# A change to a kernel

A Trainium2 kernel in Tile. Each change is traced through the code before it is run; then its result is given, and at the end why.

## The inputs

From the reference program:

~~~python
D_MODEL = 2048
BATCH = 1
SEQ = 256
DEPTH = 2
DEC_BATCH = 8
DEC_SEQ = 4
PAST_LEN = 2048
PAGE_SIZE = 128
N_META = 16
CONV_K = 4
CHUNK = 64
MIX_W = D_MODEL
GROUP_W = MIX_W // 4
N_HEADS_GRP = 4
HEAD_V = GROUP_W // N_HEADS_GRP
DN_DK = HEAD_V
GLA_DK = HEAD_V // 2
RET_DK = HEAD_V // 2
GLA_RANK = 16
GLA_TAU = 16
LRU_BLOCKS = N_HEADS_GRP
LRU_C = 8
ROPE_BASE = 10000.0
EPS = 1e-6
DN_QKV_W = 3 * N_HEADS_GRP * DN_DK
IN_SIZES = (DN_QKV_W, N_HEADS_GRP, N_HEADS_GRP, GROUP_W,
            N_HEADS_GRP * GLA_DK, N_HEADS_GRP * GLA_DK, GROUP_W, GLA_RANK,
            N_HEADS_GRP * RET_DK, N_HEADS_GRP * RET_DK, GROUP_W, MIX_W)
IN_W = sum(IN_SIZES)
kernel_name = 'hymba_delta_lru_gla_retention_step'
~~~

The reference program's inputs, by name, type and shape:

~~~text
x_prompt: float32 [1, 256, 2048]
x_sample: float32 [8, 4, 2048]
state_delta: float32 [2, 8, 4, 128, 128]
state_delta_conv: float32 [2, 8, 3, 1536]
state_lru: float32 [2, 8, 512]
state_lru_conv: float32 [2, 8, 3, 512]
state_gla: float32 [2, 8, 4, 64, 128]
state_ret: float32 [2, 8, 4, 64, 128]
meta_tokens: float32 [16, 2048]
norm_w: float32 [2, 2048]
w_in: float32 [2, 2048, 6168]
conv_a: float32 [2, 4, 1536]
a_log: float32 [2, 4]
dt_bias: float32 [2, 4]
norm_a: float32 [2, 128]
conv_b: float32 [2, 4, 512]
conv_b_bias: float32 [2, 512]
lru_wa: float32 [2, 4, 128, 128]
lru_ba: float32 [2, 512]
lru_wx: float32 [2, 4, 128, 128]
lru_bx: float32 [2, 512]
lru_lambda: float32 [2, 512]
gla_w2: float32 [2, 16, 256]
gla_b2: float32 [2, 256]
norm_c: float32 [2, 128]
w_out: float32 [2, 2048, 2048]
final_norm: float32 [2048]
~~~

## The kernel

This version passes the check below. Parts that the changes do not touch are left out, as marked.

~~~python
import math
from contextlib import ExitStack
import numpy as np
import concourse.bass as bass
import concourse.tile as tile
from concourse import mybir
from concourse._compat import with_exitstack
F32 = mybir.dt.float32
F32R = mybir.dt.float32r
U8 = mybir.dt.uint8
AF = mybir.ActivationFunctionType
ALU = mybir.AluOpType
PSUM = bass.MemoryType.PSUM
DRAM = bass.MemoryType.DRAM
L = 2
T = 304
TP = 272
KT = 16
NM = 16
NIN = 49
CH = [(0, 128), (128, 128), (256, 48)]
LEVELS = [64, 32, 16, 8, 4, 2, 1]
LN = {64: 256, 32: 256, 16: 256, 8: 272, 4: 272, 2: 304, 1: 304}
MLEV = [16, 8, 4, 2, 1]
def tile_order():
    o = [("small", 0)]
    def mat(m):
        for p in range(2):
            o.extend([(m + "q", p), (m + "k", p), (m + "v", 2 * p), (m + "v", 2 * p + 1)])
    for p in range(2):
        for h in (2 * p, 2 * p + 1):
            o += [("conv", 4 + h), ("conv", h), ("conv", 8 + h)]
        if p == 0:
            o += [("conv", 12 + n) for n in range(4)]
            mat("g")
    mat("r")
    o += [("gate", i) for i in GATES]
    return o
KU = 4
HB = 5
RB = 5
NH = KT // KU
NW = 16
NN = 20
NS9 = 5
KEEP = 5
LATE = 19
RETIRE = 32
HOLD = 24
BACKLOG = 2
QUEUE = 3
MARGIN = 0.2
SLACK = 0.4
SLICED = ("levm", "cst", "par", "bufs", "cvo", "o", "xs")
BIG = ("xh", "xl", "xf")
FT = 4
PARTS = (slice(0, 1), slice(1, KU))
WARM = 10
LAG = 4
SMALL = 8
SERIAL = True
FREE = 1
LOADK = 2
POLL = 1
CSTU = 9
SPARE = 6
GATES = [4, 5, 6, 7, 0, 1, 8, 9, 10, 11, 12, 13, 14, 15, 2, 3]
ORDER = tile_order()
def columns(kind, i):
    if kind == "conv":
        return (128 * i if i < 12 else 1544 + 128 * (i - 12)), 128
    base = {"gq": 2056, "gk": 2312, "gv": 2568, "rq": 3096, "rk": 3352, "rv": 3608, "gate": 4120}[kind]
    return base + 128 * i, 128
PC = {}
_n = 0
for _l in range(L):
    for _k, _w in (("nw", 16), ("cva", 48), ("cvb", 16), ("cbb", 4), ("lba", 4), ("lbx", 4), ("lam", 4),
                   ("na", 1), ("nc", 1), ("glb", 2), ("al", 1), ("dtb", 1)):
        PC[_k, _l] = _n
        _n += _w
PC["fn"] = _n
NPAR = _n + 16
CC = {}
_n = 0
for _k, _w in (("id", 128), ("mask", 304), ("rm", 304), ("m8", 8), ("so", 96), ("st", 128), ("sm", 96), ("TS", 12), ("dec", 6), ("sgn", 1), ("hm", 1), ("hs", 2), ("m4", 4), ("um", 1), ("T4", 2)):
    CC[_k] = _n
    _n += _w
NCST = _n
def seq_of(c, j):
    if c < 2:
        return 0, j
    return (0, j) if j < 16 else (1 + (j - 16) // 4, (j - 16) % 4)
def slot(u, j):
    if j < 16:
        return 16 * u + j
    b, t = (j - 16) // 4, (j - 16) % 4
    return 32 + 32 * (b % 3) + 16 * u + 4 * (b // 3) + t
def constants():
    f = np.float32
    c = np.zeros((128, NCST), f)
    def put(name, a):
        c[:, CC[name]:CC[name] + a.shape[1]] = a
# ... lines 103 to 106 left out
    D = np.zeros((128, 4, T), f)
    FS = np.zeros((128, 2, T), f)
    TS = np.zeros((128, 3, 4), f)
    rm = np.ones((128, T), f)
    for ci, (c0, n) in enumerate(CH):
        for j in range(n):
# ... lines 113 to 119 left out
            for i in range(j, n):
                si, pi = seq_of(ci, i)
                if si != sj:
                    continue
                mask[j, c0 + i] = 0
                for h in range(4):
# ... lines 126 to 149 left out
    pos = np.concatenate([np.arange(TP), np.tile(2048 + np.arange(4), 8)]).astype(f)
# ... lines 151 to 180 left out
class Clocks:
    def __init__(self):
        self.t = dict.fromkeys("PAVGSD", 0.0)
        self.wrote, self.read, self.slot = {}, {}, {}
        self.turn = {}
        self.held = {"V": [], "G": []}
        self.ready = 0.0
        self.last = ""
    @property
    def pe(self):
        return self.t["P"]
    def key(self, ap):
        n = ap.tensor.name
        n = self.slot.get(n, n)
        if n.split("_")[0] in BIG:
            return n, ap.offset % (KT * T) // T
        return (n, ap.offset) if n.split("_")[0] in SLICED else n
    def seen(self, table, k, kind="-", late=0.0):
        end, by = table.get(k, (0.0, kind))
        return end + late if by == kind else end + 0.1
    def free(self, ap):
        k = self.key(ap)
        return max(self.seen(self.wrote, k), self.seen(self.read, k))
    def settled(self, ap):
        return self.seen(self.wrote, self.key(ap)) + SLACK <= self.pe
    def op(self, kind, cost, outs, ins, pair=False):
        outs, ins = [self.key(x) for x in outs], [self.key(x) for x in ins]
        own = kind if kind not in "SG" else ""
        late = 0.12 if kind == "G" else 0.0
        start = max([self.t[kind]] + [self.seen(self.wrote, k, kind if kind == "G" else own, late) for k in ins] +
                    [self.seen(self.wrote, k, kind) for k in outs if kind != "S" or self.wrote.get(k, "  ")[1] != "S"] +
                    [self.seen(self.read, k, own) for k in outs])
        if pair:
# ... lines 214 to 216 left out
            self.held[kind] = self.held[kind][-7:] + [(start, start + cost)]
        if kind == "P" and cost < 0.2 and outs[0][:4] == "main" and self.last != "main":
            cost += 0.06
        if kind == "P":
# ... lines 221 to 233 left out
def size(ap):
    n = 1
    for s in ap.shape[1:]:
        n *= s
    return n
# ... lines 239 to 255 left out
class Engine:
    def __init__(self, real, kind, clocks):
        self.real, self.kind, self.clocks = real, kind, clocks
    def __getattr__(self, name):
        f = getattr(self.real, name)
        def call(*a, **k):
            r = f(*a, **k)
            aps = [x for x in a if hasattr(x, "tensor")]
            out = k["out"] if "out" in k else aps.pop(0)
            ins = aps + [v for q, v in k.items() if q != "out" and hasattr(v, "tensor")]
            cols = None if self.kind == "P" else sum(size(x) == 1 for x in ins)
            if self.kind == "P" and ins[0].dtype == F32R:
                cols = 1
            wide = [x for x in ins if size(x) > 1 and x.tensor.name.split("_")[0] not in ("main", "d", "e")]
            self.clocks.op(self.kind, price(self.kind, name, size(out), out, cols), [out], ins,
                           self.kind in "VG" and len(wide) > 1)
            return r
        return call
class Threads:
    def __init__(self, clocks):
        self.live, self.clocks = [], clocks
    def add(self, g, first=False, tag=None):
        t = [g, self.clocks.ready, tag]
        self.live.insert(0, t) if first else self.live.append(t)
    def poll(self, slack=BACKLOG):
        c = self.clocks
        for t in list(self.live):
            if t[1] > c.pe or max(c.t["A"], c.t["V"]) > c.pe + slack or not self.banks(t[2]):
                continue
            c.ready = 0.0
            try:
                next(t[0])
                t[1] = c.ready
            except StopIteration:
                self.live.remove(t)
    def banks(self, tag):
        c = self.clocks
        return tag is None or all(max(c.seen(c.wrote, k), c.seen(c.read, k)) <= c.pe for k in
                                  (f"{tag}{(c.turn.get(tag, -1) + 1 + i) % 3}" for i in range(FREE)))
    def vacant(self, tag, n):
        c = self.clocks
        while not all(max(c.seen(c.wrote, k), c.seen(c.read, k)) <= c.pe for k in
                      (f"{tag}{(c.turn.get(tag, -1) + 1 + i) % 3}" for i in range(n))):
            yield
    def idle(self):
        self.clocks.t["P"] += 0.2
        self.poll()
@with_exitstack
def trunk(ctx: ExitStack, tc: tile.TileContext, I, O):
    nc = tc.nc
    clk = Clocks()
    pe, act, dve, pool, sp = (Engine(e, k, clk) for e, k in ((nc.tensor, "P"), (nc.scalar, "A"), (nc.vector, "V"),
                                                             (nc.gpsimd, "G"), (nc.sync, "S")))
    mul, add, sub = ALU.mult, ALU.add, ALU.subtract
    table = [None]
    SETS = {AF.Exp: ("natural_log_exp_and_others",), AF.Ln: ("natural_log_exp_and_others",),
            AF.Silu: ("silu_and_others",), AF.Sigmoid: ("sigmoid_and_others",),
            AF.Tanh: ("sigmoid_and_others", "silu_and_others")}
    def tables(func):
        want = SETS.get(func)
        if want and table[0] not in want:
            nc.scalar.preload_act_table_set(want[0])
            clk.t["A"] += 1.3
            table[0] = want[0]
    def activ(out, in_, func, **kw):
        tables(func)
        act.activation(out, in_, func, **kw)
    def store(out, in_):
        r = clk.ready
        sp.dma_start(out=out, in_=in_)
        clk.ready = r
    def put(out, in_):
        r = clk.ready
        while clk.t["S"] > clk.pe + QUEUE:
            clk.ready = 0.0
            yield
        clk.ready = max(clk.ready, r)
        store(out, in_)
    def settled(*bs):
        while not all(clk.settled(b) for b in bs):
            yield
    one = ctx.enter_context(tc.tile_pool(name="one", bufs=1))
    wp = ctx.enter_context(tc.tile_pool(name="wp", bufs=3))
    two = ctx.enter_context(tc.tile_pool(name="two", bufs=2))
    pm = ctx.enter_context(tc.tile_pool(name="pm", bufs=2, space=PSUM))
    pb = ctx.enter_context(tc.tile_pool(name="pb", bufs=3, space=PSUM))
    dr = ctx.enter_context(tc.tile_pool(name="dr", bufs=1, space=DRAM))
    ctx.enter_context(tc.manual_schedule())
    cst = one.tile([128, NCST], F32, name="cst")
    par = one.tile([128, NPAR], F32, name="par")
    levm = one.tile([128, len(MLEV), 88], U8, name="levm")
    ones = one.tile([128, 128], F32, name="ones")
    onesr = one.tile([128, 128], F32R, name="onesr")
    eps = one.tile([128, 4], F32, name="eps")
    def C(name, a=0, n=1):
        return cst[:, CC[name] + a:CC[name] + a + n]
    def PA(name, l, a=0, n=1):
        k = PC[name, l] if (name, l) in PC else PC[name]
        return par[:, k + a:k + a + n]
    ident = C("id", 0, 128)
    xh = one.tile([128, KT, T], F32R, name="xh", tag="xh")
    xl = one.tile([128, KT, T], F32R, name="xl")
    rstd = one.tile([128, T], F32, name="rstd")
    ssq = one.tile([128, T], F32, name="ssq")
    bufs = one.tile([128, 16, 24], F32, name="bufs")
    cvo = one.tile([128, 16, 27], F32, name="cvo")
    lst = one.tile([128, L, 4, 8], F32, name="lst")
    lso = one.tile([128, 4, 9], F32, name="lso")
    col = one.tile([128, 4, 3, 4], F32, name="col")
    coef = one.tile([128, 1], F32, name="coef")
    nlam = one.tile([128, 8], F32, name="nlam")
    glP = {}
    zk = [one.tile([128, 320], F32, name=f"zk{i}") for i in range(2)]
    zq = [one.tile([128, 2, 152], F32, name=f"zq{i}") for i in range(2)]
    lx = {k: one.tile([128, 288], F32, name=f"lx{k}") for k in "dgr"}
    tails = {k: one.tile([16, 128], F32, name=f"ktb{k}") for k in "gr"}
    els = one.tile([128, 12], F32, name="els")
    diag = one.tile([128, 6], F32, name="diag")
    o_dram = dr.tile([128, KT, T], F32, name="o_dram")
    xs_dram = dr.tile([128, KT, T], F32, name="xs_dram")
    dxs = [dr.tile([20, 1024], F32, name=f"dx{i}") for i in range(2 * L)]
    scr_rows = [dr.tile([8, T], F32, name=f"rows{l}") for l in range(L)]
    tags = {}
    def fixed(tag, shape, dtype=F32):
        t = one.tile(shape, dtype, name=tag, tag=tag)
        tags[t.tensor.name] = clk.slot[t.tensor.name] = tag
        return t
    def recast(b, dtype):
        t = fixed(tags.pop(b.tensor.name), list(b.shape), dtype)
        if b.tensor.name in lent:
            lent[t.tensor.name] = lent.pop(b.tensor.name)
        return t
    def place(i, dtype):
        return fixed(f"m{i}", [128, T], dtype)
    xin = [place(i, F32) for i in range(KT)]
    sqs = [place(KT + i, F32) for i in range(6)]
    mh, ml = {}, {}
    wides = [[0.0, fixed(f"g{i}", [128, 384])] for i in range(NW)]
    narrows = [[0.0, fixed(f"n{i}", [128, T])] for i in range(NN)]
    spare, lent = [], {}
    S9s = [[0.0, fixed(f"s9.{i}", [128, 9, 128])] for i in range(NS9)]
    at = {"e": 0}
    def lend(old):
        spare.clear()
        lent.clear()
        for i in range(2 * KT):
            b = place(i, F32)
            lent[b.tensor.name] = i // 2
            spare.append([max([clk.pe] + [clk.free(t) for t in old]), b])
    def ripe(q):
        return [x for x in q if x[0] <= clk.pe]
    def choose(wide):
        w = ripe(wides)
        if wide:
            return wides, w
        m = [x for x in ripe(spare) if lent[x[1].tensor.name] >= at["e"] - HOLD]
        n = ripe(narrows)
        if m and (at["e"] < LATE or not n):
            return spare, sorted(m, key=lambda x: -lent[x[1].tensor.name])
        return (narrows, n) if n else (wides, w if len(w) > (KEEP if waits[0] < 20 else 0) else [])
    def take(n=1, wide=False):
        r = []
        while len(r) < n:
            q, c = choose(wide)
            if c:
                q.remove(c[0])
                r.append(c[0][1])
            else:
                yield
        return r if n > 1 else r[0]
    waits = [0]
    def take_now(wide=False):
        waits[0] = 0
        for _ in range(600):
            q, c = choose(wide)
            if c:
                q.remove(c[0])
                return c[0][1]
            waits[0] += 1
            bg.idle()
        raise RuntimeError("no buffer")
    def give(*bs):
        for b in bs:
            q = spare if b.tensor.name in lent else wides if b.shape[1] == 384 else narrows
            q.append([clk.free(b), b])
    def claim(kt):
        i = GATES.index(kt)
        bs = [x for x in ripe(spare) if lent[x[1].tensor.name] == i]
        if len(bs) < 2:
            return False
        for x in bs:
            spare.remove(x)
        mh[kt], ml[kt] = place(2 * i, F32R), place(2 * i + 1, F32R)
        return True
    def take9():
        while not ripe(S9s):
            yield
        x = min(ripe(S9s), key=lambda x: x[0])
        S9s.remove(x)
        return x[1]
    def give9(*bs):
        S9s.extend([clk.free(b), b] for b in bs)
    turn = clk.turn
    def spin(t, tag, n):
        turn[tag] = (turn.get(tag, -1) + 1) % n
        clk.slot[t.tensor.name] = f"{tag}{turn[tag]}"
        return t
    def pt(tag):
        return spin(pb.tile([128, 512], F32, tag=tag, name=tag), tag, 3)
    def pmain():
        return spin(pm.tile([128, 512], F32, tag="main", name="main"), "main", 2)
    units = []
    for l in range(L):
        for ph, n in (("in", NIN), ("out", KT)):
            units += [(l, ph, e, q) for e in range(ph == "in", n) for q in range(NH)]
    units[:FT * NH] = [(0, "in", e, q) for q in range(NH) for e in range(1, FT + 1)]
    raws, wholes, his, los = {}, {}, {}, {}
    def load(u, to=KU):
        if u >= len(units):
            return
        l, ph, e, q = units[u]
        if u == 0:
            if u not in raws:
                raws[u] = spin(wp.tile([128, KU, 128], F32, tag="raw", name="raw", bufs=RB), "raw", RB)
            k = 0 if to < KU else 1
            store(raws[u][:, k:to, :], I["w_in"][l, e - 1][:, k:to, :])
            return
        raws[u] = spin(wp.tile([128, KU, 128], F32, tag="raw", name="raw", bufs=RB), "raw", RB)
        store(raws[u], (I["w_in"][l, e - 1] if ph == "in" else I["w_out"][l, e])[:, KU * q:KU * q + KU, :])
    def split(u):
        if u >= len(units):
            return
        r = raws.pop(u)
        his[u] = spin(wp.tile([128, KU, 128], F32R, tag="hi", name="hi", bufs=HB), "hi", HB)
        los[u] = spin(wp.tile([128, KU, 128], F32R, tag="lo", name="lo", bufs=HB), "lo", HB)
        for ks in PARTS if u == 0 else (slice(0, KU),):
            activ(his[u][:, ks], r[:, ks], AF.Copy)
        wholes[u] = r
    def low(u):
        if u in wholes:
            r = wholes.pop(u)
            for ks in PARTS if u == 0 else (slice(0, KU),):
                dve.tensor_sub(los[u][:, ks], r[:, ks], his[u][:, ks].bitcast(F32))
    bg = Threads(clk)
    got = {}
    def need(*keys):
        while not all(k in got and (not hasattr(got[k], "tensor") or clk.settled(got[k])) for k in keys):
            yield
    def x_piece(l, kt, x):
        x_split(l, kt, x)
        squares(kt, x)
    def x_split(l, kt, x):
        nw = PA("nw", l, kt)
        activ(xh[:, kt, :], x, AF.Copy, scale=nw)
        dve.scalar_tensor_tensor(xl[:, kt, :], x, nw, xh[:, kt, :].bitcast(F32), op0=mul, op1=sub)
    def squares(kt, x, sq=None, last=False):
        a = ssq[:, T - x.shape[-1]:]
        if kt == 0:
            activ(a, x, AF.Square)
        else:
            b = take_now() if sq is None else sq
            q = b[:, T - x.shape[-1]:T]
            activ(q, x, AF.Square)
            if last:
                return q
            pool.tensor_add(a, a, q)
            if sq is None:
                give(b)
    sm = {}
    def small_begin(l):
        while not ripe(S9s):
            bg.idle()
        sm["b"] = S9s.pop(S9s.index(ripe(S9s)[0]))[1]
        w = sm["b"].rearrange("p a b -> p (a b)")
        store(w[:, 0:512], I["w_small"][l])
        sm["w"] = w[:, 0:512].rearrange("p (k c) -> p k c", c=32)
    def small_scale(l):
        w = sm["b"].rearrange("p a b -> p (a b)")
        v = w[:, 512:1024].rearrange("p (k c) -> p k c", c=32)
        pool.tensor_mul(v, sm["w"], PA("nw", l, 0, KT)[:, :, None].to_broadcast([128, KT, 32]))
        sm["w"] = v
    def small_run(w, xs):
        sm["ps"] = pt("e")
        n = len(xs)
        for kt in range(KT):
            g = 32 * (kt % 4)
            for i, x in enumerate(xs):
                pe.matmul(sm["ps"][g:g + 32, :T], w[:, kt, :], x(kt), start=kt < 4 and i == 0,
                          stop=kt >= KT - 4 and i == n - 1)
    def small_end(l):
        give9(sm["b"])
        evac_plain(("small", l), sm["ps"])
    def finish_rstd(c0=0, more=None):
        ps = pt("e")
        r = rstd[:, c0:]
        pe.matmul(ps[:, c0:T], ones, ssq[:, c0:], start=True, stop=more is None)
        if more is not None:
            pe.matmul(ps[:, c0:T], ones, more, start=False, stop=True)
        activ(r, ps[:, c0:T], AF.Ln, scale=1.0 / 2048, bias=eps[:, 0:1])
        activ(r, r, AF.Exp, scale=-0.5)
    def seqs(t):
        return t[:, 275:331].rearrange("p (b s) -> p b s", s=7)
    def fours(t):
        return t[:, TP:T].rearrange("p (b s) -> p b s", s=4)
    taps = set()
    def evac_conv(l, i, ps, c0):
        while len(taps) == 3:
            bg.idle()
        taps.add(i)
        ct = spin(two.tile([128, 332], F32, tag="ct", name="ct", bufs=3), "ct", 3)
# ... lines 566 to 572 left out
        pool.tensor_copy(out=cvo[:, i, 3:27].rearrange("p (b s) -> p b s", s=3), in_=sv[:, :, 4:7])
        bg.add(conv_taps(l, i, ct, out), first=True)
    def conv_taps(l, i, ct, out):
        yield
        sv = seqs(ct)
        acc = spin(two.tile([128, 332], F32, tag="acc", name="acc"), "acc", 2)
# ... lines 579 to 592 left out
    def evac_plain(key, ps, scale=None, c0=0):
        t = take_now(key[0] in ("gk", "rk"))
        if c0 and key[0] != "gate":
            pool.memset(t[:, 0:c0], 0.0)
        if scale is None:
            dve.tensor_mul(t[:, c0:T], ps[:, c0:T], rstd[:, c0:])
        else:
            dve.scalar_tensor_tensor(t[:, c0:T], ps[:, c0:T], scale, rstd[:, c0:], op0=mul, op1=mul)
        got[key] = t
    def rows_thread(l):
# ... lines 603 to 612 left out
        R = slice(0, 64)
# ... lines 614 to 629 left out
        dve.tensor_sub(b[0:4, 0:32].rearrange("p (b s) -> p b s", s=4),
                       v[:, :, 3:4].to_broadcast([4, 8, 4]), v)
        activ(rowt[32:36, :T], a[32:36, :T], AF.Copy)
        for c0, n in ((0, 128), (128, 128), (256, 16)):
# ... lines 634 to 682 left out
    def stash(l, kt, o):
        if at["e"] > RETIRE and o.tensor.name not in lent and len(ripe(narrows)) >= SPARE:
            got["o", l, kt] = o
        else:
            yield from put(o_dram[:, kt, :], o[:, :T])
            give(o)
            got["o", l, kt] = None
    def spots(x, u, rows, src):
        x, src = x[rows], src[rows]
        pool.tensor_copy(out=x[:, 16 * u:16 * u + 16], in_=src[:, 256:TP])
        for i, n, k in ((0, 2, 3), (2, 1, 2)):
            o = x.rearrange("p (b c) -> p b c", c=32)[:, 1 + 3 * i:1 + 3 * i + n * k, :]
            o = o.rearrange("p (n k) c -> p n k c", n=n)
            b = TP + 12 * i
            for m in range(n):
                c = 16 * u + 4 * (i + m)
                pool.tensor_copy(out=o[:, m, :, c:c + 4],
                                 in_=src[:, b + 12 * m:b + 12 * m + 4 * k].rearrange("p (k t) -> p k t", t=4))
    def reads(tag, x, S9):
        ps = pt(tag)
        pe.matmul(ps[0:32, 0:128], x[:, 0:32], S9[:, 0, :], start=True, stop=True)
        for b in range(8):
            g = 32 + 32 * (b % 3)
            pe.matmul(ps[g:g + 32, 0:128], x[:, 32 + 32 * b:64 + 32 * b], S9[:, 1 + b, :], start=b < 3, stop=b > 4)
        return ps[:, 0:128]
    def hi_lo(out, x, lo, scale=None):
        r = slice(lo, lo + 32)
        if scale is None:
            dve.tensor_copy(out=out, in_=x)
            dve.tensor_sub(out[r], x[r], out[r].bitcast(F32))
        else:
            dve.tensor_scalar(out, x, scale, None, op0=mul)
            dve.scalar_tensor_tensor(out[r], x[r], scale[r], out[r].bitcast(F32), op0=mul, op1=sub)
    def spread(vm, R, blocks):
        for i in range(0, blocks.shape[1], 2):
            pool.tensor_mul(vm[:, i:i + 2], R[:, None, 128:256].bitcast(F32).to_broadcast([128, 2, 128]),
                            blocks[:, i:i + 2, None].to_broadcast([128, 2, 128]))
    def decay(S9, by):
        for i in range(0, 9, 3):
            pool.tensor_mul(S9[:, i:i + 3], S9[:, i:i + 3], by[:, i:i + 3, None].to_broadcast([128, 3, 128]))
    def copies(out, x, n):
        for b in range(2):
            c = TP + 16 * b
            pool.tensor_copy(out=out[:, 128 * b:128 * b + 16 * n].rearrange("p (u t) -> p u t", u=n),
                             in_=x[:, None, c:c + 16].to_broadcast([128, n, 16]))
    def advance(tag, S9, p0, n, products, by=None):
        ps = pt(tag)
        for i, (out, k, v) in enumerate(products):
            pe.matmul(ps[out, :128 * n], k, v, start=i == 0 or out.start > 0,
                      stop=i + 1 == len(products) or products[i + 1][0].start > 0)
        o, x = S9[:, p0:p0 + n, :], ps[:, :128 * n].rearrange("p (b v) -> p b v", v=128)
        if by is None:
            dve.tensor_add(o, o, x)
        else:
            dve.scalar_tensor_tensor(o, o, by, x, op0=mul, op1=add)
    busy = []
    def totals(tag, sq):
        while busy:
            yield
        busy.append(1)
        hi, lo = (spin(two.tile([128, T], F32R, tag=k, name=k, bufs=1), k, 1) for k in ("hq", "lq"))
        activ(hi, sq, AF.Copy)
        yield
        dve.tensor_sub(lo, sq, hi.bitcast(F32))
        yield
        ps = pt(tag)
        pe.matmul(ps[:, :T], onesr, hi, start=True, stop=False)
        pe.matmul(ps[:, :T], onesr, lo, start=False, stop=True)
        busy.clear()
        return ps
    def o_norm(tag, l, kt, ot, sq, wcol, scale, bias, lnscale):
        ps = yield from totals(tag, sq[:, :T])
        activ(sq[:, :T], ps[:, :T], AF.Ln, scale=scale, bias=bias)
        activ(sq[:, :T], sq[:, :T], AF.Exp, scale=-0.5, bias=lnscale)
        yield
        if wcol is None:
            dve.tensor_mul(ot[:, :T], ot[:, :T], sq[:, :T])
        else:
            dve.scalar_tensor_tensor(ot[:, :T], ot[:, :T], wcol, sq[:, :T], op0=mul, op1=mul)
        yield from settled(ot)
        yield from stash(l, kt, ot)
    LNC = math.log(128.0 ** -0.5)
    def delta_thread(l, p, tag):
        hs = (2 * p, 2 * p + 1)
        yield from need(("rows", l))
        dk = dr.tile([20, 1024], F32, tag="dk", name="dk", bufs=4)
        dx = dxs[2 * l + p]
        K, Q, V, KN, VB, KTL, Eb, AT, qe, egl = ({} for _ in range(10))
        yield from need(*[("conv", l, k + h) for h in hs for k in (0, 4, 8)])
        GB = yield from take(2)
        BB = yield from take(2, True)
        yield from settled(scr_rows[l])
        for h in range(2):
            yield from put(GB[h][:, :T], scr_rows[l][hs[h]:hs[h] + 1, :].to_broadcast([128, T]))
            yield from put(BB[h][:, :T], scr_rows[l][4 + hs[h]:5 + hs[h], :].to_broadcast([128, T]))
            for d, k in ((K, 4), (Q, 0), (V, 8)):
                d[h] = got.pop(("conv", l, k + hs[h]))
                activ(d[h][:, :T], d[h][:, :T], AF.Silu)
            yield
        KN = dict(enumerate((yield from take(2, True))))
# ... lines 783 to 793 left out
        for h in range(2):
            dve.tensor_mul(KN[h][:, :T], K[h][:, :T], s[h][:, :T])
            pool.tensor_copy(out=KN[h][:, 320:384].rearrange("p (u t) -> p u t", u=2),
                             in_=KN[h][:, None, TP:T].to_broadcast([128, 2, 32]))
            give(K[h], s[h])
            qe[h] = yield from take()
# ... lines 800 to 803 left out
        for h in range(2):
# ... lines 805 to 818 left out
            egl[h] = one.tile([128, 11], F32, tag=f"egl{p}{h}", name="egl")
# ... lines 820 to 831 left out
        BM = BB
# ... lines 833 to 862 left out
        for j in range(15):
            n, m = 15 - j, j // 2 + 1
            tv = tk[:, :n * m].rearrange("p (m i) -> p m i", m=m)
            pool.tensor_mul(tv, bk[:, j:j + 1, j + 1:16].to_broadcast([80, m, n]),
                            xk[:, 0:m, j:j + 1].to_broadcast([80, m, n]))
            pool.tensor_sub(xk[:, 0:m, j + 1:16], xk[:, 0:m, j + 1:16], tv)
            if j % 2:
# ... lines 870 to 877 left out
        XB = yield from take(1, True)
# ... lines 879 to 888 left out
        UF = dict(enumerate((yield from take(2, True))))
        MS = yield from take(1, True)
# ... lines 891 to 902 left out
        for h, c, a in hca:
            r = slice(32 * a, 32 * a + 32)
            k = 128 * c + 32 * a if c < 2 or a < 2 else 0
            pe.matmul(hexa(pa)[r, h, c], BM[h][r, k:k + 32], xt[r, h, c], start=True, stop=True)
        dx_ = hexa(MS)
# ... lines 908 to 917 left out
        for h in range(2):
# ... lines 919 to 922 left out
            pool.tensor_copy(out=uf[h][0:48, 2, 64:128].rearrange("p (u s) -> p u s", u=2),
                             in_=uf[h][0:48, 2:3, 16:48].to_broadcast([48, 2, 32]))
        yield
        activ(x6[0:32, :, :, 0:32], xt[0:32, :, 0:2, :], AF.Copy)
# ... lines 927 to 1004 left out
        LQ, SL, R = {}, {}, {}
# ... lines 1006 to 1032 left out
        for h in range(2):
            ps = pt(tag)
            pe.matmul(ps[:, :128], uf[h][:, 2, :], ch(VB[h], 2), start=True, stop=False)
            pe.matmul(ps[:, :128], SL[h][:, 128:256], SL[h][:, 0:128], start=False, stop=True)
            activ(ch(VN[h], 2), ps[:, :128], AF.Copy)
            hi_lo(R[h][:, 128:256], ps[:, :128], 96)
            give(UF[h], VB[h])
            yield
        for h in range(2):
# ... lines 1042 to 1046 left out
            pe.matmul(ps[:, 0:128], ch(VN[h], 0), AT[h][:, 0:128], start=True, stop=True)
            pe.matmul(ps[:, 128:256], SS[h][:, 0:128], qe[h][:, 128:256], start=True, stop=False)
            pe.matmul(ps[:, 128:256], ch(VN[h], 1), AT[h][:, 128:256], start=False, stop=True)
            pe.matmul(ps[:, 256:304], sel[:, 0:128], C("so", 48, 48), start=True, stop=False)
            pe.matmul(ps[:, 256:304], ch(VN[h], 2), AT[h][:, 256:304], start=False, stop=True)
            activ(sel[:, :T], ps[:, :T], AF.Copy)
            activ(lq[:, :T], ps[:, :T], AF.Square, scale=math.sqrt(1e6 / 16384.0))
# ... lines 1054 to 1142 left out
    def pair_thread(l, p, m, tag):
# ... lines 1144 to 1164 left out
        Q, K = got.pop((m + "q", l, p)), got.pop((m + "k", l, p))
        V = [got.pop((m + "v", l, 2 * p + h)) for h in range(2)]
# ... lines 1167 to 1169 left out
        kt = (yield from take()) if m == "g" else None
        AT = yield from take(2)
        VT = yield from take(2, True)
        if m == "g":
            P_ = glP[p][:, :T]
            activ(qe[:, :T], P_, AF.Exp, scale=-1.0 / 16)
            dve.tensor_scalar(els[:, 0:2], P_[:, 127:256:128], -1.0 / 16, None, op0=mul)
            dve.tensor_scalar(els[:, 2:11], P_[:, 271:304:4], -1.0 / 16, None, op0=mul)
            dve.tensor_sub(fours(kt), fours(P_), fours(P_)[:, :, 3:4].to_broadcast([128, 8, 4]))
            pool.memset(K[:, T:384], 0.0)
            yield
# ... lines 1181 to 1184 left out
            E = yield from take()
# ... lines 1186 to 1210 left out
        if m == "r":
            yield from bg.vacant(tag, 2)
            ps2 = [pt(tag), pt(tag)]
            for c, (c0, n) in enumerate(CH):
# ... lines 1215 to 1235 left out
        else:
            D = yield from take()
            E = yield from take()
            stage = {}
            def prep(k, part):
# ... lines 1241 to 1245 left out
                if part == 0:
                    ref = vw(P_)[:, :, 0, s - 1:s].to_broadcast([128, nb, s])
                    dve.tensor_sub(vw(d)[:, :, 0, :], vw(P_)[:, :, 0, :], ref)
                    dve.tensor_sub(vw(d)[:, :, 1, :], ref, vw(P_)[:, :, 1, :])
# ... lines 1250 to 1257 left out
            def gram(k):
                s = LEVELS[k]
                n = LN[s]
                Z, Y = zk[k % 2], zq[k % 2]
                ps = pt(tag)
                late = lambda h, a, w: ps[:, 152 * h + a:152 * h + a + w]
                for c0 in range(0, n, 128):
                    for b in (0,) if s == 64 or c0 == 256 else (0, 64):
                        a, w = c0 // 2 + b // 2, min(max(32, s), (n - c0) // 2)
                        o = ps[b:b + 64, 0:304].rearrange("p (h a) -> p h a", h=2)[:, :, a:a + w]
# ... lines 1268 to 1300 left out
        KTL = yield from take()
        R = yield from take(2)
        R = [recast(x, F32R) for x in R]
# ... lines 1304 to 1321 left out
        for b in range(2):
            hm = C("hs", 0, 2)[:, :, None].to_broadcast([128, 2, 64])
            v, k = ps2[:, 128 * b:128 * b + 128], ps2[:, 256 + 128 * b:384 + 128 * b]
            sc = C("T4", p) if m == "r" else None
# ... lines 1326 to 1344 left out
        SS = yield from take()
# ... lines 1346 to 1365 left out
        sqs_ = yield from take(2)
        yield from bg.vacant(tag, 2)
        ps = [pt(tag), pt(tag)]
        for h in range(2):
            r = slice(64 * h, 64 * h + 64)
            pe.matmul(ps[h][:, 128:256], SS[r, 0:128], qe[r, 128:256], start=True, stop=False)
        for h in range(2):
            pe.matmul(ps[h][:, 128:256], VT[h][:, 128:256], AT[h][:, 128:256], start=False, stop=True)
            pe.matmul(ps[h][:, 0:128], VT[h][:, 0:128], AT[h][:, 0:128], start=True, stop=True)
            pe.matmul(ps[h][:, 256:304], sel[:, 0:128], C("so", 48 * h, 48), start=True, stop=False)
            pe.matmul(ps[h][:, 256:304], VT[h][:, 256:384], AT[h][:, 256:304], start=False, stop=True)
            activ(AT[h][:, :T], ps[h][:, :T], AF.Copy)
            activ(sqs_[h][:, :T], ps[h][:, :T], AF.Square)
# ... lines 1379 to 1403 left out
    def skip(l):
        return NM if l == L - 1 else 0
    def gate_thread(l):
        c0 = skip(l)
        for k0 in range(0, KT, 2):
            ks = GATES[k0:k0 + 2]
            for kt in ks:
                while at["e"] < RETIRE or not claim(kt):
                    yield
            os_ = {}
# ... lines 1414 to 1435 left out
    def level_masks():
        yield from need(("conv", 0, 5))
        for k in range(len(MLEV)):
            b = yield from take()
            yield from put(b[:, :88], I["lev"][:, k, :])
            yield from settled(b)
            pool.tensor_copy(out=levm[:, k, :], in_=b[:, :88])
            give(b)
            yield
    def mixers(l):
        if l:
            lend([*mh.values(), *ml.values()])
        def chain():
            yield from rows_thread(l)
            for p in range(2):
                yield from pair_thread(l, p, "g", "e")
        def rets():
            if SERIAL:
                yield from lru_thread(l, "e")
            for p in range(2):
                yield from pair_thread(l, p, "r", "e")
        def deltas():
            for p in range(2):
                yield from delta_thread(l, p, "d")
        bg.add(gate_thread(l))
        bg.add(deltas(), tag="d")
        bg.add(chain(), tag="e")
        if not SERIAL:
            bg.add(lru_thread(l, "e"), tag="e")
        bg.add(rets(), tag="e")
    nc.scalar.preload_act_table_set("silu_and_others")
    table[0] = "silu_and_others"
    def load_x(k, n):
        for j in range(k, k + n):
            store(xin[j], I["x"][:, j, :])
    load_x(0, 1)
    store(par, I["par"])
    load(0, 1)
    load_x(1, 1)
    load(0, KU)
    load_x(2, 2)
    for u in range(1, RB):
        load(u)
    load_x(KU, 2 * KU)
    for t, v in ((ones, 1.0), (eps[:, 0:1], 1e-6), (eps[:, 1:2], 1e-12),
                 (eps[:, 2:3], LNC), (eps[:, 3:4], 1e-37), (col, 0.0),
                 (lx["d"], 0.0), (lx["g"], 0.0), (lx["r"], 0.0), (diag, 0.0), (zk[0], 0.0), (zk[1], 0.0), (zq[0], 0.0), (zq[1], 0.0)):
        pool.memset(t, v)
    activ(onesr, ones, AF.Copy)
    warm = pt("e")
    for _ in range(WARM):
        pe.matmul(warm[:, :128], ones, ones, start=True, stop=True)
    for kt in range(KU):
        x_split(0, kt, xin[kt])
        if kt < HB - 1:
            split(kt)
            if kt < HB - 2:
                low(kt)
                load(kt + RB)
    for kt in range(LAG):
        squares(kt, xin[kt], sqs[kt % 6])
    def begin(u):
        kt = KU + u
        if kt < KT:
            x_split(0, kt, xin[kt])
        low(u + HB - 2)
        split(u + HB - 1)
        load(u + HB - 2 + RB)
        for k in range(LAG + u, KT) if kt == KT else (LAG + u,):
            squares(k, xin[k], sqs[k % 6])
        if u == 0:
            load_x(3 * KU, KU)
        if u == CSTU:
            store(cst, I["cst"])
            store(bufs, I["bufs"][0])
            store(lst, I["s_lru"])
        if u == 6:
            small_begin(0)
        if u == CSTU + 1:
            z = S9s[-1][1].rearrange("p a b -> p (a b)")[0:20, 0:1024]
            pool.memset(z, 0.0)
            for x in dxs:
                store(x, z)
            S9s[-1][0] = clk.free(S9s[-1][1])
        if kt == KT:
            small_scale(0)
            bg.add(level_masks())
    def first_small():
        small_run(sm["w"], [lambda k: xin[k]])
        lend(xin + sqs)
        small_end(0)
    ys, xres, main, normed, xf = [], {}, {}, set(), None
    def normalize(l):
        normed.add(l)
        finish_rstd()
        if l:
            small_end(l)
    def evac_out(l, e, ps, xf):
        xb = xres.pop(e)
        xr = xb[:, skip(l):T]
        dve.tensor_add(xr, ps[:, skip(l):T], xr)
        if l == 0:
            store(xs_dram[:, e, :], xr)
            x_piece(1, e, xr)
            give(xb)
            if e == SMALL:
                small_begin(1)
        else:
            ys.append(squares(e, xr, last=e == KT - 1))
            dve.tensor_scalar(xf[:, e, :], xr, PA("fn", 0, e), None, op0=mul)
            give(xb)
    for u, (l, ph, e, q) in enumerate(units):
        if u == FT * NH - 2:
            first_small()
        if u <= KT - KU:
            begin(u)
        else:
            low(u + HB - 2)
            split(u + HB - 1)
            if LOADK == 0:
                load(u + HB - 2 + RB)
        if ph == "in" and q == 0:
            if u == 0 or units[u - 1][0] < l:
                mixers(l)
            at["e"] = e
        if ph == "out" and q == 0:
            at["e"] = NIN
            if e == KT // 2:
                tables(AF.Ln)
            if e == 0 and l == L - 1:
                xf = one.tile([128, KT, T], F32, name="xf", tag="xh").rearrange("p k t -> p (k t)")
                xf = xf[:, :KT * (T - NM)].rearrange("p (k t) -> p k t", t=T - NM)
            if e == 0:
                while not all(("m", l, k) in got for k in range(KT)):
                    bg.idle()
            for k in ((0, 1) if e == 0 else (e + 1,)):
                if k < KT:
                    xres[k] = take_now()
                    store(xres[k][:, :T], (I["x"] if l == 0 else xs_dram)[:, k, :])
        if q == 0:
            main[e] = pt("d") if 2 <= u <= FT * NH else pmain()
        cur = main[e]
        a, b = ([t[:, k, :] for k in range(KT)] for t in (xh, xl)) if ph == "in" else (mh, ml)
        c0 = skip(l) if ph == "out" or ORDER[e][0] in ("gate", "gq", "rq") else 0
        if l == L - 1 and ph == "in" and ORDER[e][0] == "conv" and ORDER[e][1] < 4:
            c0 = NM - 4
        for k in range(KU):
            kt = KU * q + k
            if ph == "out":
                kt = GATES[kt]
            wk, wl = his[u][:, k, :], los[u][:, k, :]
            first, last = q == 0 and k == 0, q == NH - 1 and k == KU - 1
            pe.matmul(cur[:, c0:T], wk, a[kt][:, c0:], start=first, stop=False)
            pe.matmul(cur[:, c0:T], wk, b[kt][:, c0:], start=False, stop=False)
            pe.matmul(cur[:, c0:T], wl, a[kt][:, c0:], start=False, stop=last)
            if k + 1 == LOADK and u > KT - KU:
                load(u + HB - 2 + RB)
            if not last and k % POLL == POLL - 1:
                bg.poll()
        del his[u], los[u]
        if l and ph == "in" and (e, q) == (1, 1):
            clk.ready = 0.0
            small_run(sm["w"], [lambda k: xh[:, k, :].bitcast(F32), lambda k: xl[:, k, :].bitcast(F32)])
            normalize(l)
        if q == NH - 1:
            clk.ready = 0.0
            if ph == "out":
                evac_out(l, e, cur, xf)
                continue
            kind, i = ORDER[e]
            if l not in normed:
                normalize(l)
            if kind == "conv":
                evac_conv(l, i, cur, c0)
                if i == 11:
                    store(O["cv"][l], cvo)
                    if l + 1 < L:
                        store(bufs, I["bufs"][l + 1])
            else:
                evac_plain((kind, l, i), cur, 0.125 if kind == "gq" else None, c0)
            bg.poll()
    finish_rstd(NM, ys[-1])
    k = 0
    for n in (1, 1, 2, 4, 4, 4):
        g = xf[:, k:k + n, :]
        dve.tensor_mul(g, g, rstd[:, None, NM:].to_broadcast([128, n, T - NM]))
        store(O["y"][:, k:k + n, :], g)
        k += n
OUTS = {"y": (128, KT, T - NM), "p_delta": (L, 4, 128, 128), "s_delta": (L, 4, 128, 8, 128),
        "cv": (L, 128, 16, 27), "lru": (L, 128, 4, 9), "p_gla": (L, 2, 128, 128), "s_gla": (L, 2, 128, 8, 128),
        "p_ret": (L, 2, 128, 128), "s_ret": (L, 2, 128, 8, 128)}
def pack(i):
    f = np.float32
    i = {k: np.asarray(v) for k, v in i.items()}
    d = {}
    x = np.concatenate([i["meta_tokens"], i["x_prompt"][0], i["x_sample"].reshape(32, 2048)], 0)
    d["x"] = x.T.reshape(16, 128, T).transpose(1, 0, 2)
    w = i["w_in"].reshape(L, 16, 128, -1)
    wt = np.zeros((L, NIN - 1, 128, 16, 128), f)
    ws = np.zeros((L, 128, 16, 32), f)
    for e, (kind, k) in enumerate(ORDER):
        if kind == "small":
            for dst, src, n in ((0, 1536, 4), (4, 1540, 4), (8, 3080, 16)):
                ws[:, :, :, dst:dst + n] = w[:, :, :, src:src + n].transpose(0, 2, 1, 3)
        else:
            c0, n = columns(kind, k)
            wt[:, e - 1] = w[:, :, :, c0:c0 + n].transpose(0, 2, 1, 3)
    d["w_small"] = ws.reshape(L, 128, KU, 128)
    d["w_in"] = wt
    wo = i["w_out"].reshape(L, 16, 128, 16, 128)[:, GATES]
    d["w_out"] = wo.transpose(0, 3, 2, 1, 4)
    p = np.zeros((128, NPAR), f)
    def put(name, l, a):
        k = PC[name, l] if (name, l) in PC else PC[name]
        p[:a.shape[0], k:k + a.shape[1]] = a
    for l in range(L):
        put("nw", l, i["norm_w"][l].reshape(16, 128).T)
        put("cva", l, i["conv_a"][l].reshape(4, 12, 128).transpose(2, 1, 0).reshape(128, 48))
        put("cvb", l, i["conv_b"][l].reshape(4, 4, 128).transpose(2, 1, 0).reshape(128, 16))
        for k, n in (("cbb", "conv_b_bias"), ("lba", "lru_ba"), ("lbx", "lru_bx"), ("lam", "lru_lambda")):
            put(k, l, i[n][l].reshape(4, 128).T)
        put("na", l, i["norm_a"][l][:, None])
        put("nc", l, i["norm_c"][l][:, None])
        put("glb", l, i["gla_b2"][l].reshape(2, 128).T)
        put("al", l, i["a_log"][l][:, None])
        put("dtb", l, i["dt_bias"][l][:, None])
    put("fn", None, i["final_norm"].reshape(16, 128).T)
    d["par"] = p
    xid = np.zeros((2, 40, 8, 16), f)
    for r in range(2):
        for m in range(8):
            xid[r, :, m, 2 * m + r] = 1
    d["xid"] = xid.reshape(80, 128)
    d["cst"], d["lev"], d["ret"] = constants()
    cb = np.concatenate([i["state_delta_conv"].reshape(L, 8, 3, 12, 128),
                         i["state_lru_conv"].reshape(L, 8, 3, 4, 128)], 3)
    d["bufs"] = cb.transpose(0, 4, 3, 1, 2).reshape(L, 128, 16, 24)
    d["s_lru"] = i["state_lru"].reshape(L, 8, 4, 128).transpose(3, 0, 2, 1)
    d["w2"] = i["gla_w2"].transpose(1, 0, 2)
# ... lines 1675 to 1679 left out
def unpack(r):
    y = r["y"].transpose(2, 1, 0).reshape(288, 2048)
    cv = r["cv"].reshape(L, 128, 16, 9, 3).transpose(0, 3, 4, 2, 1).reshape(L, 9, 3, 2048)
    lru = r["lru"].transpose(0, 3, 2, 1).reshape(L, 9, 512)
    mat = lambda a: a.reshape(L, 4, -1, 8, 128).transpose(0, 3, 1, 2, 4)
    pm = lambda a: a.reshape(L, 1, 4, -1, 128)
    out = (y[None, 0:256], y[256:].reshape(8, 4, 2048),
           pm(r["p_delta"]), cv[:, 0:1, :, :1536], lru[:, 0:1], cv[:, 0:1, :, 1536:], pm(r["p_gla"]), pm(r["p_ret"]),
           mat(r["s_delta"]), cv[:, 1:, :, :1536], lru[:, 1:], cv[:, 1:, :, 1536:], mat(r["s_gla"]), mat(r["s_ret"]))
    return tuple(np.ascontiguousarray(a) for a in out)
def kernel(**inputs):
    import concourse.bacc as _bacc
    from concourse.bass_utils import run_bass_kernel_spmd as _run
    nc = _bacc.Bacc("TRN2", target_bir_lowering=False, num_devices=1)
    packed = pack(inputs)
    arrays = {f"in_{k}_dram": v for k, v in packed.items()}
    I = {k: nc.dram_tensor(f"in_{k}_dram", v.shape, mybir.dt.from_np(v.dtype), kind="ExternalInput").ap()
         for k, v in packed.items()}
    O = {k: nc.dram_tensor(f"out_{k}_dram", s, F32, kind="ExternalOutput").ap() for k, s in OUTS.items()}
# ... lines 1699 to 1703 left out
~~~

## The check

Each version is built for the chip and then run in the instruction-level simulator with its race detector on. The run must end, and the outputs must be finite and agree with the reference within bounds. A version can fail by a data race, a semaphore race, a deadlock, NaN or inf, wrong values, a read of memory that it has not written, or a refusal by the build. The simulator fills memory that was never written with NaN and refuses most reads of bytes that still belong to an earlier tile. Tile gives a tile its slot at its first write; tiles of one tag take their slots in the order in which the code first writes them, while other ready work may be reordered; a deadlock over slots is found when the kernel is built.

## Change 1, to the kernel above

~~~diff
--- before.py
+++ after.py
@@ -55,8 +55,7 @@
 BIG = ("xh", "xl", "xf")
 FT = 4
 PARTS = (slice(0, 1), slice(1, KU))
-WARM = 10
-LAG = 4
+WARM = 8
 SMALL = 8
 SERIAL = True
 FREE = 1
@@ -468,7 +467,8 @@
     for l in range(L):
         for ph, n in (("in", NIN), ("out", KT)):
             units += [(l, ph, e, q) for e in range(ph == "in", n) for q in range(NH)]
-    units[:FT * NH] = [(0, "in", e, q) for q in range(NH) for e in range(1, FT + 1)]
+    units[:FT * NH] = ([(0, "first", k, 0) for k in range(KT - KU)] +
+                       [(0, "in", e, NH - 1) for e in range(1, FT + 1)])
     raws, wholes, his, los = {}, {}, {}, {}
     def load(u, to=KU):
         if u >= len(units):
@@ -478,9 +478,12 @@
             if u not in raws:
                 raws[u] = spin(wp.tile([128, KU, 128], F32, tag="raw", name="raw", bufs=RB), "raw", RB)
             k = 0 if to < KU else 1
-            store(raws[u][:, k:to, :], I["w_in"][l, e - 1][:, k:to, :])
+            store(raws[u][:, k:to, :], I["w_first"][0][:, k:to, :])
             return
         raws[u] = spin(wp.tile([128, KU, 128], F32, tag="raw", name="raw", bufs=RB), "raw", RB)
+        if ph == "first":
+            store(raws[u], I["w_first"][e])
+            return
         store(raws[u], (I["w_in"][l, e - 1] if ph == "in" else I["w_out"][l, e])[:, KU * q:KU * q + KU, :])
     def split(u):
         if u >= len(units):
@@ -1468,15 +1471,14 @@
     def load_x(k, n):
         for j in range(k, k + n):
             store(xin[j], I["x"][:, j, :])
+    act.dma_start(out=par, in_=I["par"])
     load_x(0, 1)
-    store(par, I["par"])
     load(0, 1)
-    load_x(1, 1)
     load(0, KU)
-    load_x(2, 2)
     for u in range(1, RB):
+        load_x(u, 1)
         load(u)
-    load_x(KU, 2 * KU)
+    load_x(RB, 1)
     for t, v in ((ones, 1.0), (eps[:, 0:1], 1e-6), (eps[:, 1:2], 1e-12),
                  (eps[:, 2:3], LNC), (eps[:, 3:4], 1e-37), (col, 0.0),
                  (lx["d"], 0.0), (lx["g"], 0.0), (lx["r"], 0.0), (diag, 0.0), (zk[0], 0.0), (zk[1], 0.0), (zq[0], 0.0), (zq[1], 0.0)):
@@ -1485,39 +1487,33 @@
     warm = pt("e")
     for _ in range(WARM):
         pe.matmul(warm[:, :128], ones, ones, start=True, stop=True)
-    for kt in range(KU):
+    for kt in range(HB - 1):
         x_split(0, kt, xin[kt])
-        if kt < HB - 1:
-            split(kt)
-            if kt < HB - 2:
-                low(kt)
-                load(kt + RB)
-    for kt in range(LAG):
+        split(kt)
+        if kt < HB - 2:
+            low(kt)
+            load(kt + RB)
+            load_x(kt + RB + 1, 1)
+    for kt in range(HB - 2):
         squares(kt, xin[kt], sqs[kt % 6])
     def begin(u):
-        kt = KU + u
-        if kt < KT:
-            x_split(0, kt, xin[kt])
+        k = u + HB - 1
+        if k < KT:
+            x_split(0, k, xin[k])
         low(u + HB - 2)
         split(u + HB - 1)
         load(u + HB - 2 + RB)
-        for k in range(LAG + u, KT) if kt == KT else (LAG + u,):
+        if u + HB + RB - 1 < KT:
+            load_x(u + HB + RB - 1, 1)
+        for k in range(u + HB - 2, KT if u == KT - KU else u + HB - 1):
             squares(k, xin[k], sqs[k % 6])
-        if u == 0:
-            load_x(3 * KU, KU)
         if u == CSTU:
             store(cst, I["cst"])
             store(bufs, I["bufs"][0])
             store(lst, I["s_lru"])
         if u == 6:
             small_begin(0)
-        if u == CSTU + 1:
-            z = S9s[-1][1].rearrange("p a b -> p (a b)")[0:20, 0:1024]
-            pool.memset(z, 0.0)
-            for x in dxs:
-                store(x, z)
-            S9s[-1][0] = clk.free(S9s[-1][1])
-        if kt == KT:
+        if u == KT - KU:
             small_scale(0)
             bg.add(level_masks())
     def first_small():
@@ -1554,8 +1550,21 @@
             split(u + HB - 1)
             if LOADK == 0:
                 load(u + HB - 2 + RB)
+        if u == 0:
+            mixers(0)
+            main.update((i, pmain() if i < 3 else pt("d")) for i in range(1, FT + 1))
+        if ph == "first":
+            for i in range(KU):
+                wk, wl = his[u][:, i, :], los[u][:, i, :]
+                cur = main[1 + i]
+                pe.matmul(cur[:, :T], wk, xh[:, e, :], start=u == 0, stop=False)
+                pe.matmul(cur[:, :T], wk, xl[:, e, :], start=False, stop=False)
+                pe.matmul(cur[:, :T], wl, xh[:, e, :], start=False, stop=False)
+                bg.poll()
+            del his[u], los[u]
+            continue
         if ph == "in" and q == 0:
-            if u == 0 or units[u - 1][0] < l:
+            if units[u - 1][0] < l:
                 mixers(l)
             at["e"] = e
         if ph == "out" and q == 0:
@@ -1573,7 +1582,7 @@
                     xres[k] = take_now()
                     store(xres[k][:, :T], (I["x"] if l == 0 else xs_dram)[:, k, :])
         if q == 0:
-            main[e] = pt("d") if 2 <= u <= FT * NH else pmain()
+            main[e] = pt("d") if u == FT * NH else pmain()
         cur = main[e]
         a, b = ([t[:, k, :] for k in range(KT)] for t in (xh, xl)) if ph == "in" else (mh, ml)
         c0 = skip(l) if ph == "out" or ORDER[e][0] in ("gate", "gq", "rq") else 0
@@ -1642,6 +1651,7 @@
             wt[:, e - 1] = w[:, :, :, c0:c0 + n].transpose(0, 2, 1, 3)
     d["w_small"] = ws.reshape(L, 128, KU, 128)
     d["w_in"] = wt
+    d["w_first"] = wt[0, :FT, :, :KT - KU].transpose(2, 1, 0, 3)
     wo = i["w_out"].reshape(L, 16, 128, 16, 128)[:, GATES]
     d["w_out"] = wo.transpose(0, 3, 2, 1, 4)
     p = np.zeros((128, NPAR), f)
~~~

### Trace

1. Hunks in order.
- Constants: `WARM` goes from 10 to 8 and `LAG` is removed.
- `units[:16]`: becomes 12 `"first"` units plus 4 `"in"` units with q=3.
- `load`: unit 0 and the "first" units read `I["w_first"]`.
- Preamble: `par` is loaded by `act.dma_start`, and the `load_x` calls are interleaved with `load`.
- Prologue and `begin`: indices are rewritten, and the block that memset `z` and stored it into all `dxs` is removed.
- Main loop: the call of `mixers(0)`, made at u=0 before too, and the making of the four accumulators move into a new `if u == 0` block, with a new matmul body for "first".
- `pt("d") if u == FT * NH` replaces the old range test.
- `pack`: gains `w_first`.

2. Shape of `w_first`. `wt[0, :FT, :, :KT - KU]` is (4,128,12,128), and `transpose(2, 1, 0, 3)` gives (12,128,4,128). `I["w_first"][e]` is therefore [128,4,128], matching `raw`. Index [k][p, i, :] is the weight slice of output tile 1+i at contraction tile k. The loop pairs `his[u][:, i, :]` with `main[1 + i]` and `xh[:, e, :]`, which agrees. Unit 0 loads slice 0:1 and then 1:4, so the raw tile is complete. `pack`'s final lines are left out, but the array enters `d` like `w_in`.

3. Are all the x tiles loaded and split in time? Loads: 0; 1 to 4 in the loop; 5; prologue 6, 7, 8; then `u + 9` for u=0..6, giving 9 to 15. Splits: prologue 0..3, then `k = u + 4` for u=0..11, giving 4..15. At u=0 the matmuls use tile 0. At u=6 they use tile 6, split at u=2. Units 12 to 15 use kt 12 to 15, the last split at u=11. Every read follows its write.

4. Squares: prologue 0, 1, 2; `begin(u)` does u+3, giving 3..14 for u=0..11; at u=12 `range(15, 16)`. All sixteen occur once, in order, before `finish_rstd`. That call comes at the end of u=12, because (0,"in",1,3) has q=NH-1. `sqs[k % 6]` reuse is ordered by Tile. `first_small()` still comes at u=14, after `small_scale(0)` at u=12 and `small_begin(0)` at u=6.

5. Could the weight ring stall? `raw` has 5 slots. Loads 0..4 precede; the prologue does split(kt), low(kt), load(kt+5) for kt<3, and split(3). At u=0: low(3), split(4), load(8), which takes the slot of raw 3 after its last reader. At u=6: low(9), split(10), load(14). At u=12: low(15), split(16), load(20). From u=13 `load(u + 8)` runs inside the kt loop. `hi` holds five at most: at u=0, units 0 to 4. No cycle is formed.

6. PSUM accumulation. At u=0 `pmain() if i < 3 else pt("d")` gives main twice and "d" twice, so `pm` with two buffers is not exceeded. Each tile opens with `start=u == 0` once and closes at its q=3 unit, k=3. Are two groups open in one bank? Each is a [128,512] F32 tile, one full 2 KiB bank, so the four groups occupy four banks. The Trainium skill's PSUM page makes a start clear only its own bank. At u=16, e=5 takes the third "d", as before. `c0` is 0 for layer 0, so all matmuls cover columns 0:304.

7. `act.dma_start(out=par, ...)`. The DMA page says DMAs may be issued from ACT through HWDGE, and plain loads are allowed there. Tile orders it before the `PA("nw", ...)` readers. `price` is partly left out, so its handling of this name is unseen.

8. `at["e"]` stays 0 through u=15, then becomes 5. `choose` compares `lent[...] >= at["e"] - HOLD`, negative either way. `mixers(l)` for l=1 still fires on `units[u - 1][0] < l`. `bg.poll()` at u=0 runs the threads after `mixers(0)`, as needed. Closed.

9. The removed block. It held `pool.memset(z, 0.0)` and `store(x, z)` for each of the four `dxs`. Does anything printed take its place? No: no other printed line writes `dxs`, and the tiles `dr.tile([20, 1024], F32, name=f"dx{i}")` remain. `delta_thread` still takes `dx = dxs[2 * l + p]`.

10. Does the thread itself fill all of `dx`? The size is 20 x 1024 words, which is twenty blocks of 32 x 32 (two heads, ten blocks of 32 over 304 columns). The solve works in `xk` with 80 partitions, on `xk[:, 0:m, j + 1:16]` with m up to 8. The seed `xid` is `(2, 40, 8, 16)`: 40 half-blocks, each a 16 x 16 inverse, so 40 x 256 = 10240 words. `dx` holds 20480 words. The solution thus covers half of it, the two diagonal 16 x 16 squares of each 32 x 32 block. The other half has no source in the solve and should be zero.

11. Are those other words read? The later matmul contracts over `r = slice(32 * a, 32 * a + 32)` with `xt[r, h, c]`, and `activ(x6[0:32, :, :, 0:32], xt[0:32, :, 0:2, :], AF.Copy)` takes full 32-wide blocks. So the consumer uses full 32 x 32 blocks including the off-diagonal squares. The lines joining `dx` to `xt` are left out. The printed sizes, and the four separate `dx` tiles, fit a round trip through pre-zeroed DRAM.

12. Effect: with the zeros gone, the off-diagonal words of `dx` are never written and hold the NaN fill. They would load into `xt`, and the PE sums across all 32 rows, so NaN would spread into the inverse, then VN, the delta outputs and the states.

13. Weighing: the re-ordered loads, splits and accumulators close. The missing zero fill of `dxs` is the one fault, on every schedule. It is expected to appear as NaN in the delta mixer; a report of a never-written read is the neighbouring possibility. The residual doubt is the unseen link from `dx` to `xt`.

Verdict before the run: it produces NaN or inf (chance of passing: 13 in 100).

### Result

The version produced NaN or inf.

~~~text
NonfiniteError: dx0_104 has 4096 nan elements, 50%
~~~

## Trying a fix

Steps 9 to 12 found this fault. The message names `dx0_104`, one of the tiles in `dxs`. Its 4096 NaN elements at 50% mean 8192 words checked, likely eight 32 x 32 blocks whose two off-diagonal 16 x 16 squares, 512 words each, lost their zeros.

~~~diff
--- before.py
+++ after.py
@@ -1514,4 +1514,10 @@
         if u == 6:
             small_begin(0)
+        if u == CSTU + 1:
+            z = S9s[-1][1].rearrange("p a b -> p (a b)")[0:20, 0:1024]
+            pool.memset(z, 0.0)
+            for x in dxs:
+                store(x, z)
+            S9s[-1][0] = clk.free(S9s[-1][1])
         if u == KT - KU:
             small_scale(0)
~~~

All four `dxs` are zeroed at u=10, before `small_end(0)` and the conv tiles can release `delta_thread`, so its partial writes land on zeros. `small_begin(0)` at u=6 takes the first ripe entry of `S9s`, so the last is free to hold `z`, and no new tile is made. The remaining risk is a second fault that the NaN hid in the reordered loads or the ACT load of `par`; the trace closes those orders. Chance of passing: 92 in 100.

The patched version passed the check.

The run confirms that putting the zero fill back removes the NaN and that the reordered loads, splits and accumulators agree with the reference in the simulator; the patched version was not run on a chip. It cures the fault and keeps the change apart from that deletion. It does not prove that the check read eight blocks, a guess at left-out lines of `delta_thread`. In that guess the 512 words are the two off-diagonal squares of one block together; each 16 x 16 square has 256.

## Why change 1 failed

The rule is that of the stated check: memory never written holds NaN, so a buffer read more widely than its remaining writers fill needs its own fill, unless the read is narrowed or the writers are widened to match. In the passing kernel the block under `if u == CSTU + 1:` gave `dxs` that fill before `delta_thread` used it.

A chip would likely be harmed too (not run). No printed line would set those DRAM words, and `xt[r, h, c]` is contracted over 32 rows.

The trace in hindsight. Step 9 decided it and holds: the zero fill is gone and no printed line replaces it. Steps 10 and 11 inferred the path from the solve through `dx` to `xt`, whose lines are left out; the first run settles only that `dx0` was read half unwritten. Step 12's spread into the outputs was not reached, since the message names `dx0_104` itself. The first run stopped there and compared no outputs; the patched version passed the whole check, which bears out the orders closed in steps 3 to 8, the ACT-issued `par` load included. Step 7 calls `price` partly left out; in fact none of its lines is printed, which changes nothing in the verdict.

To carry over. When a change rewrites a start-up routine, list each removed fill and ask which later reads cover more of that buffer than its remaining writers do; here a solve that likely writes only diagonal squares needed the zeros between them.
